# A change to a kernel

A Trainium2 kernel in Tile. Each change is traced through the code before it is run; then its result is given, and at the end why.

## The inputs

From the reference program:

~~~python
D_MODEL = 1024
BATCH = 1
SEQ = 2048
DEPTH = 2
N_MIXERS = 2
N_A_LAYERS = (DEPTH + 1) // 2
N_B_LAYERS = DEPTH // 2
BRANCH = D_MODEL
CONFORMER_K = 31
SHORT_K = 3
ALPHA = (2.0 * DEPTH) ** 0.25
BETA = (8.0 * DEPTH) ** -0.25
LN_EPS = 1e-5
kernel_name = "hybrid_conformer_shortconv_deepnorm_adaln"
_drawn_inputs = setup_inputs
def setup_inputs(seed: int = 0) -> dict:
    key = jax.random.key(seed)
    ks = jax.random.split(key, 20)
    d, e = D_MODEL, BRANCH
    f32 = jnp.float32
    nrm = lambda k, shape, s: jax.random.normal(k, shape, f32) * s
    return {
        "x": nrm(ks[0], (BATCH, SEQ, d), 1.0),
        "c": nrm(ks[1], (BATCH, d), 1.0),
        "ada_w": nrm(ks[2], (DEPTH, d, 3 * d), 0.5 * d ** -0.5),
        "ada_b": nrm(ks[3], (DEPTH, 3 * d), 0.01),
        "a_w_in": nrm(ks[4], (N_A_LAYERS, d, 3 * e), d ** -0.5),
        "a_b_in": nrm(ks[5], (N_A_LAYERS, 3 * e), 0.01),
        "a_conv_w": nrm(ks[6], (N_A_LAYERS, CONFORMER_K, e), CONFORMER_K ** -0.5),
        "a_conv_b": nrm(ks[7], (N_A_LAYERS, e), 0.01),
        "a_ln_g": 1.0 + nrm(ks[8], (N_A_LAYERS, e), 0.02),
        "a_ln_b": nrm(ks[9], (N_A_LAYERS, e), 0.01),
        "a_w_out": nrm(ks[10], (N_A_LAYERS, e, d), BETA * e ** -0.5),
        "a_b_out": nrm(ks[11], (N_A_LAYERS, d), 0.01),
        "b_w_in": nrm(ks[12], (N_B_LAYERS, d, 4 * e), d ** -0.5),
        "b_conv_w": nrm(ks[13], (N_B_LAYERS, SHORT_K, e), SHORT_K ** -0.5),
        "b_w_out": nrm(ks[14], (N_B_LAYERS, e, d), BETA * e ** -0.5),
        "post_ln_g": 1.0 + nrm(ks[15], (DEPTH, d), 0.02),
        "post_ln_b": nrm(ks[16], (DEPTH, d), 0.01),
    }
def setup_inputs(seed=0):
    import zlib
    import numpy as np
    out = dict(_drawn_inputs(seed))
    spreads = {}
    factors = {'ada_b': 8.0,
     'a_b_in': 8.0,
     'a_conv_b': 8.0,
     'a_ln_g': 8.0,
     'a_ln_b': 8.0,
     'a_b_out': 8.0,
     'post_ln_b': 4.099}
    for name, (base, spread) in spreads.items():
        noise = np.random.default_rng([zlib.crc32(name.encode()), seed]).standard_normal(out[name].shape)
        drawn = base * np.exp(spread * noise) if base else spread * noise
        out[name] = __import__('jax').numpy.asarray(drawn.astype(out[name].dtype))
    for name, factor in factors.items():
        out[name] = (out[name] * factor).astype(out[name].dtype)
    return out
~~~

## The kernel

This version passes the check below. Parts that the changes do not touch are left out, as marked.

~~~python
from collections import deque
from contextlib import ExitStack
import concourse.bass as bass
import concourse.tile as tile
from concourse import mybir
from concourse.masks import make_identity
from concourse._compat import with_exitstack
F32 = mybir.dt.float32
F32R = mybir.dt.float32r
AF = mybir.ActivationFunctionType
ALU = mybir.AluOpType
PSUM = bass.MemoryType.PSUM
DRAM = bass.MemoryType.DRAM
P = 128
D = 1024
S = 2048
K = D // P
KH = K // 2
T = 512
NT = T // P
NQ = S // T
KA = 31
KB = 3
HA = KA // 2
DEPTH = 2
# ... lines 26 to 34 stand in the diff
def hybrid_trunk(ctx, tc, x, c, ada_w, ada_b, a_w_in, a_b_in, a_conv_w, a_conv_b,
                 a_ln_g, a_ln_b, a_w_out, a_b_out, b_w_in, b_conv_w, b_w_out,
                 post_ln_g, post_ln_b, out):
    nc = tc.nc
    pool = lambda name, bufs=1, **kw: ctx.enter_context(tc.tile_pool(name=name, bufs=bufs, **kw))
    const = pool("const")
    dram = pool("dram", space=DRAM)
    sb = pool("sb")
    psum = pool("psum", space=PSUM)
    def st(tag, shape, name, dtype=F32):
        return sb.tile(shape, dtype, tag=tag, bufs=BUFS[tag], name=name)
    def bank(tag, name):
        return psum.tile([P, T], F32, tag=tag, bufs=BANKS[tag], name=name)
    chains = {}
    def load(dst, src, chain="w"):
        with ExitStack() as order:
            for key in {"w", chain}:
                if key in chains:
                    order.enter_context(tc.issue_after(chains[key]))
# ... lines 54 to 59 stand in the diff
    def transpose(*args):
        return tc.keep_in_program_order(nc.tensor.transpose(*args))
    clock = [0]
# ... lines 63 to 71 stand in the diff
        waiting[:] = [w for w in waiting if w[0] > clock[0]]
        for job in due:
            job()
    ident = const.tile([P, P], F32, name="ident")
    make_identity(nc, ident)
    ones = const.tile([P, P], F32, name="ones")
    nc.vector.memset(ones, 1.0)
# ... lines 79 to 82 left out
    col = {}
    cols = lambda v: v.rearrange("(j p) -> j p", p=P)
    first = [("c", cols(c[0]), K),
             ("ada_b0", cols(ada_b[0]), 3 * K)]
    second = [("ada_b1", cols(ada_b[1]), 3 * K),
# ... lines 88 to 91 left out
              ("wb", b_conv_w[0].rearrange("k (j p) -> (k j) p", p=P), KB * K)]
    wa = a_conv_w[0].rearrange("k (j p) -> (k j) p", p=P)
    half = KA * K // 2
    def place_columns(ct, g):
        o = 0
# ... lines 97 to 109 stand in the diff
            ct = const.tile([P, n], F32, name=f"cols{gi}")
        nc.vector.tensor_copy(ct, pt[:, :n])
        place_columns(ct, g)
    second_columns = const.tile([P, sum(r[2] for r in second)], F32, name="second_columns")
    place_columns(second_columns, second)
    load_columns(0, first)
    cond = const.tile([P, K], F32, name="cond")
# ... lines 117 to 126 stand in the diff
    h_dram = [dt_([P, 2, HA + S // 2], f"h_dram{e}") for e in range(K)]
    z_dram = dt_([NQ, K, P, T], "z_dram")
    acc_dram = dt_([NQ, K, P, T], "acc_dram")
    cc_dram = dt_([NQ, K, P, T], "cc_dram")
    x1_dram = dt_([NQ, NT, P, D], "x1_dram")
    gb_dram = dt_([2, P, T], "gb_dram")
# ... lines 133 to 141 stand in the diff
    def split(src, hi, lo, eng=None):
        nc.scalar.copy(hi, src)
        (eng or nc.gpsimd).tensor_tensor(lo, src, hi.bitcast(F32), op=ALU.subtract)
    def u_tile(src, name, eng=None):
        hi = st("u", [P, T], name + "h", F32R)
        lo = st("u", [P, T], name + "l", F32R)
# ... lines 148 to 168 stand in the diff
            U["b21"].append(u_tile(fs[1], name + "b21"))
    def u_second(U, f0, f1, name):
        (b11, b21), (b12, b22) = f0, f1
        tt = lambda o, a, b: nc.vector.tensor_tensor(o, a, b, op=ALU.subtract)
        with urgent():
            tt(b11, b12, b11)
# ... lines 175 to 186 stand in the diff
        def __init__(self, w, key, c0, c1, sc, U, before, after):
            self.w, self.key, self.c0, self.c1, self.sc = w, key, c0, c1, sc
            self.U, self.before, self.after = U, before, after
# ... lines 190 to 196 stand in the diff
            while p not in self.parts:
                next(self.gen)
            return self.parts[p]
        def make(self):
            if self.key in kept:
                for n, p in enumerate(PARTS):
                    wt = st("w", [P, 2, KH, P], f"w{self.name}_{p}", F32R)
                    load(wt.bitcast(F32), kept[self.key][n])
                    self.parts[p] = wt
                    yield
                return
            keep = kept[self.key] = dt_([7, P, 2, KH, P], f"kept{self.name}")
            raws = []
            for j, c in enumerate((self.c0, self.c1)):
                raw = st("raw", [P, K, P], f"raw{self.name}_{j}")
# ... lines 212 to 221 stand in the diff
                    src = a12
                elif p == 5:
                    tt(s, a21, a22, op=ALU.add)
# ... lines 225 to 239 stand in the diff
        BLOCK = {1: "b11", 2: "b21", 3: "b22", 4: "t4", 5: "t1", 6: "t2", 7: "t3"}
# ... lines 241 to 247 stand in the diff
            start, stop = first and i == 0, i == KH - 1
            matmul(ps, wt[:, 0, i], uh, start=start, stop=False,
                             skip_group_check=not first)
            matmul(ps, wt[:, 0, i], ul, start=False, stop=False,
                             skip_group_check=not first)
            matmul(ps, wt[:, 1, i], uh, start=False, stop=stop,
                             skip_group_check=not first)
        def evacuate(self, p):
            t, bk = self.t, self.banks
            scale, bias0, bias1 = self.before
# ... lines 258 to 266 stand in the diff
                else:
                    nc.vector.scalar_tensor_tensor(out=t[key], in0=bk[b], scalar=scale, in1=t[key],
                                                   op0=ALU.mult, op1=ALU.add)
            with urgent():
                if p == 1:
                    snap("c11", "x", scale, bias0)
# ... lines 273 to 282 left out
                elif p == 7:
                    add("c22", "x", 1.0)
                    self.after(self, "c22")
                else:
                    self.after(self, "c21")
    def product(pair, p, ks=range(KH)):
        for i in ks:
            pair.mm(p, i)
            if i == KH - 1:
# ... lines 292 to 302 stand in the diff
    ab0 = const.tile([P, 2, K], F32, name="ab0")
    nc.vector.tensor_copy(ab0[:, 0], col["ada_b0"][:, :K])
# ... lines 305 to 323 stand in the diff
                                        ab0[:, m, 2 * i:2 * i + 2], op=ALU.add)
    sh1 = const.tile([P, K], F32, name="sh1")
    sc1 = const.tile([P, K], F32, name="sc1")
    def ada_sum(l, m, h, res):
        o = m * D + h * T
        acc = res[l, m, h] = st("uf", [P, T], f"ada{l}_{m}_{h}")
        for kk in range(0, K, 2):
            raw = st("raw", [P, 2, T], f"adaw{l}_{m}_{h}_{kk}")
            load(raw, ada_w[l, kk * P:(kk + 2) * P, o:o + T].rearrange("(j p) n -> p j n", p=P),
                 "back")
            for j in range(2):
                nc.scalar.activation(raw[:, j], raw[:, j], AF.Identity,
                                     scale=cond[:, kk + j:kk + j + 1])
            if kk == 0:
                nc.gpsimd.tensor_tensor(acc, raw[:, 0], raw[:, 1], op=ALU.add)
            else:
                for j in range(2):
                    nc.gpsimd.tensor_tensor(acc, acc, raw[:, j], op=ALU.add)
            yield
    def modulation_b(m, h, acc):
        mod = (sh1, sc1)[m]
        pm = bank("tp", f"pmb{m}_{h}")
# ... lines 346 to 351 left out
    def fold_gate(l, h, w_out, acc, bias=None):
        sl = slice(h * T, (h + 1) * T)
        grow = st("uf", [P, T], f"grow{l}_{h}")
        load(grow, ada_b[l:l + 1, 2 * D + h * T:2 * D + (h + 1) * T].broadcast_to([P, T]), "back")
        pg = bank("tp", f"pg{l}_{h}")
        matmul(pg, ones, acc, start=True, stop=True)
        nc.vector.tensor_tensor(grow, pg, grow, op=ALU.add)
        nc.gpsimd.tensor_scalar(grow, grow, 1.0 / ALPHA, None, op0=ALU.mult)
        if bias is not None:
# ... lines 361 to 374 stand in the diff
    stats = {}
    carry = const.tile([P, K], F32, name="carry")
    nc.gpsimd.memset(carry, 0.0)
    negb = const.tile([P, K], F32, name="negb")
    def conv_a(e, sc):
        R = HA + 1
        tiles = {}
        even = lambda r: tiles["h"][:, 0, r:r + T]
        odd = lambda r: tiles["h"][:, 1, r + 1:r + 1 + T]
        both = lambda r: tiles["xs"][:, r:r + T]
        name = f"{sc}_{e}"
        def mac(out, src, w, acc, op=ALU.add):
# ... lines 387 to 400 left out
            xs = tiles["xs"] = st("xs", [P, HA + T], f"xs{name}")
# ... lines 402 to 438 left out
        order = [odds.popleft(), odds.popleft()]
# ... lines 440 to 454 left out
    held = [False]
    def statistics(e, q, acc):
# ... lines 457 to 462 left out
        pt = bank("tp", f"pl{q}_{e}")
        for t in range(NT):
            transpose(pt[:, t * P:(t + 1) * P], acc[:, t * P:(t + 1) * P], ident)
        with urgent():
            for t in range(NT):
                nc.vector.bn_stats(stats[q][:, t, e, :], pt[:, t * P:(t + 1) * P])
    def conv_steps(n):
        for _ in range(min(n, len(todo))):
            todo.popleft()()
    w_in_a, w_in_b = a_w_in[0], b_w_in[0]
    half_b = const.tile([P, 2, K], F32, name="half_b")
# ... lines 474 to 492 stand in the diff
        return after
    def after_zz(e, sc):
        def after(pair, key):
            t = pair.t
# ... lines 497 to 507 stand in the diff
        res = []
        for e in range(K):
            res.append(Pair(w_in_a, ("a", e), e * P, D + e * P, sc, U,
                            (0.5, half_b[:, 0, e:e + 1], None), after_ag(e, sc)))
            if e % 2:
                f = e - 1
                res.append(Pair(w_in_a, ("z", f), 2 * D + f * P, 2 * D + e * P, sc, U,
                                (1.0, bias(2, f), bias(2, e)), after_zz(f, sc)))
# ... lines 516 to 521 stand in the diff
        with urgent():
            for t in range(NT):
                nc.vector.bn_aggr(mv[:, :, t], stats[q][:, t])
            nc.gpsimd.tensor_scalar(sb_[:, 1], mv[:, 1], EPS, None, op0=ALU.add)
            nc.gpsimd.tensor_tensor(sb_[:, 0], sb_[:, 1], mhalf.broadcast_to([P, NT]), op=ALU.pow)
            nc.vector.scalar_tensor_tensor(out=sb_[:, 1], in0=mv[:, 0], scalar=-1.0, in1=sb_[:, 0],
                                           op0=ALU.mult, op1=ALU.mult)
        rows = []
        for i in range(2):
            pt = bank("tp", f"pb{q}_{i}")
# ... lines 532 to 537 left out
        for e in range(K):
            v = st("uf", [P, T], f"v{q}_{e}")
            load(v, acc_dram[q, e], "n")
            zz = st("uf", [P, T], f"zz{q}_{e}")
            load(zz, z_dram[q, e], "n")
            with urgent():
                nc.vector.tensor_tensor(v, rows[0], v, op=ALU.mult)
                nc.vector.tensor_tensor(v, rows[1], v, op=ALU.add)
                nc.scalar.activation(v, v, AF.Silu, scale=col["ln_g"][:, e:e + 1],
# ... lines 547 to 552 stand in the diff
        for e in range(K):
            v = st("uf", [P, T], f"vb{q}_{e}")
            load(v, cc_dram[q, e], "n")
            with urgent():
                gs.append(u_tile(v, f"gb{q}_{e}", nc.vector if e % 2 else nc.gpsimd))
    def row_tiles(name, src):
# ... lines 559 to 564 left out
    def out_rows(q, l):
        wide = lambda ap: (lambda h: ap[:, h * T:(h + 1) * T].broadcast_to([P, T]))
        rows = [row_tiles(f"g{l}_{q}", wide(post_ln_g[l:l + 1, :])),
                row_tiles(f"b{l}_{q}", wide(post_ln_b[l:l + 1, :]))]
        if l == 0:
            rows.append(row_tiles(f"gb{q}", lambda h: gb_dram[h]))
        return rows
    def mixer_out(q, l, gs, rows, fs=None):
# ... lines 573 to 575 left out
        src, dst = ((ends[0], mid), (mid, ends[1]))[l]
        rts, s6s, late_ = {}, [], deque()
        def residual(t, h):
# ... lines 579 to 583 left out
            if h == 0:
                s6s.append(const.tile([P, 2, 6], F32, tag="s6o", bufs=5, name=f"s6{l}_{q}_{t}"))
        def finish(t, rs, mv):
            eng = nc.gpsimd if l == 0 else nc.vector
            nb = const.tile([P, 1], F32, tag="nb", bufs=6, name=f"nb{l}_{q}_{t}")
            nc.vector.scalar_tensor_tensor(out=nb, in0=mv[:, 0:1], scalar=-1.0, in1=rs,
                                           op0=ALU.mult, op1=ALU.mult)
            for h in range(2):
                r = rts[t, h]
                eng = nc.gpsimd if (t + h) % 2 else nc.vector
                nc.scalar.activation(r, r, AF.Identity, scale=rs, bias=nb)
                eng.tensor_tensor(r, r, g[h], op=ALU.mult)
# ... lines 596 to 602 stand in the diff
                for j in range(4):
                    transpose(pt[:, j * P:(j + 1) * P], rts[t, h][:, j * P:(j + 1) * P], ident)
                with urgent():
                    for j in range(4):
                        k = h * 4 + j
                        nc.scalar.activation(fs[k][:, t * P:(t + 1) * P],
                                             pt[:, j * P:(j + 1) * P], AF.Identity,
                                             scale=sc1[:, k:k + 1], bias=sh1[:, k:k + 1])
# ... lines 611 to 625 left out
        for h in range(2):
# ... lines 627 to 631 left out
            for group in ks:
# ... lines 633 to 635 left out
                for t in range(NT):
# ... lines 637 to 644 left out
                    if len(group) > 1:
                        yield
                if h == 0 and group[0] >= 4:
                    residual(group[0] - 4, 1)
                if len(group) == 1:
# ... lines 650 to 656 stand in the diff
            for hf in range(2):
                nc.gpsimd.tensor_copy(hbs[hf][:, :1], halo_b[:, hf, e:e + 1])
                nc.gpsimd.tensor_copy(halo_b[:, hf, e:e + 1], hbs[hf][:, T:T + 1])
            for hf in range(2):
                views = [hbs[hf][:, 1:1 + T], hbs[1 - hf][:, hf:hf + T], hbs[hf][:, :T]]
                cc = cc_tiles[e, sc, hf] = st("ta", [P, T + 1], f"cc{pair.name}_{hf}")[:, :T]
                nc.scalar.activation(cc, views[0], AF.Identity, scale=wbc(2))
# ... lines 664 to 669 stand in the diff
                hb = t["hb1"] = st("ta", [P, T + 1], f"hb1{pair.name}")
                nc.gpsimd.tensor_tensor(hb[:, 1:], t["c12"], t["c22"], op=ALU.mult)
            elif key == "c21":
                hb = st("ta", [P, T + 1], f"hb0{pair.name}")
                nc.vector.tensor_tensor(hb[:, 1:], pair.banks["x"], t["c11"], op=ALU.mult)
                conv(pair, (hb, t["hb1"]))
        return after
    def after_zb(e, sc):
        def after(pair, key):
# ... lines 679 to 691 stand in the diff
            if key == "c22":
                gate(1, t["c22"], nc.gpsimd)
            if key == "c21":
                gate(0, pair.banks["x"], nc.vector)
                done(0)
            if key in ("c12", "c22") and {"c12", "c22"} <= seen:
                done(1)
        return after
    def pairs_b(sc, U):
        res = []
        for e in range(K):
            res.append(Pair(w_in_b, ("c", e), D + e * P, 2 * D + e * P, sc, U,
                            (1.0, None, None), after_cv(e, sc)))
            res.append(Pair(w_in_b, ("b", e), 3 * D + e * P, e * P, sc, U,
                            (1.0, None, None), after_zb(e, sc)))
        return res
    US = {(l, sc): {n: [] for n in UN} for l in range(2) for sc in range(2)}
    col1 = lambda t: (lambda k: t[:, k:k + 1])
    gs = {(l, q): [] for l in range(2) for q in range(NQ)}
    wanted = deque((e, sc) for sc in range(2) for e in range(K))
    def queue_convs():
        while wanted and all(wanted[0] + (hf,) in windows for hf in range(2)):
            conv_a(*wanted.popleft())
    def u_parts(U, f0, f1, name):
        u_first(U, f0, name)
# ... lines 717 to 755 stand in the diff
    def background_b():
        res = {}
        for h in range(2):
            for _ in ada_sum(1, 2, h, res):
                yield
                yield
        for h in range(2):
            for _ in fold_gate(1, h, b_w_out[0], res[1, 2, h]):
# ... lines 764 to 786 stand in the diff
    def begin_out(q, l, rows):
        if l == 0:
            fu[q] = [st("u", [P, T], f"ub{q}_{k}") for k in range(K)]
        outs[l, q] = mixer_out(q, l, gs[l, q], rows, fu.get(q))
        next(outs[l, q])
    def wait(n, gen):
        for _ in range(n):
            yield
        yield from gen
    def run_out(l, q, *beside):
        for _ in outs[l, q]:
            tick(RATE["o"], *beside)
        for gen in beside:
            for _ in gen:
                pass
    def join_first(sc):
        for i in range(KH):
# ... lines 804 to 866 stand in the diff
def kernel(**inputs):
    import numpy as _np
    import concourse.bacc as _bacc
    import concourse.tile as _tile
    from concourse import mybir as _mybir
    from concourse.bass_utils import run_bass_kernel_spmd as _run
    nc = _bacc.Bacc("TRN2", target_bir_lowering=False, num_devices=1)
    arrays, args = {}, []
    for name in _INS:
# ... lines 876 to 879 left out
        args.append(nc.dram_tensor(f"in_{name}_dram", a.shape, _mybir.dt.from_np(a.dtype),
                                   kind="ExternalInput").ap())
    args.append(nc.dram_tensor("out_0_dram", (S, D), F32, kind="ExternalOutput").ap())
# ... lines 883 to 886 left out
~~~

## The check

Each version is built for the chip and then run in the instruction-level simulator with its race detector on. The run must end, and the outputs must be finite and agree with the reference within bounds. A version can fail by a data race, a semaphore race, a deadlock, NaN or inf, wrong values, a read of memory that it has not written, or a refusal by the build. The simulator fills memory that was never written with NaN and refuses most reads of bytes that still belong to an earlier tile. Tile gives a tile its slot at its first write; tiles of one tag take their slots in the order in which the code first writes them, while other ready work may be reordered; a deadlock over slots is found when the kernel is built.

## Change 1, to the kernel above

~~~diff
--- before.py
+++ after.py
@@ -26,9 +26,9 @@
 ALPHA = (2.0 * DEPTH) ** 0.25
 EPS = 1e-5
 BOOST = 100000
-BUFS = dict(u=56, raw=4, s=1, w=5, ta=8, hin=2, xs=1, pt=1, acc=3, tv=2, uf=6)
+BUFS = dict(u=56, raw=4, s=1, w=5, ta=8, hin=1, xk=2, xs=1, pt=1, acc=3, tv=2, uf=6)
 BANKS = dict(mm=4, tp=2, conv=2)
-RATE = dict(a=3, b=3, o=1)
+RATE = dict(a=3.2, b=3.4, o=1)
 LAG = 8
 LEAD = 3
 @with_exitstack
@@ -54,6 +54,19 @@
             chains[chain] = nc.sync.dma_start(dst, src).ins
     def store(dst, src):
         nc.sync.dma_start(dst, src)
+    late = []
+    def store_late(dst, src, then=None):
+        late.append((dst, src, then))
+    def flush(after=None):
+        with ExitStack() as order:
+            if after is not None:
+                order.enter_context(tc.issue_after(after.ins))
+            for dst, src, _ in late:
+                nc.scalar.dma_start(dst, src)
+        for *_, then in late:
+            if then is not None:
+                then()
+        late.clear()
     urgent = lambda: tc.high_priority(offset=BOOST)
     def matmul(*args, **kw):
         return tc.keep_in_program_order(nc.tensor.matmul(*args, **kw))
@@ -63,9 +76,12 @@
     waiting = []
     def defer(ticks, job):
         waiting.append((clock[0] + ticks, job))
+    due_taps = [0.0]
     def tick(taps, *gens):
         clock[0] += 1
-        conv_steps(taps)
+        due_taps[0] += taps
+        conv_steps(int(due_taps[0]))
+        due_taps[0] -= int(due_taps[0])
         for gen in gens:
             next(gen, None)
         due = [job for at, job in waiting if at <= clock[0]]
@@ -97,13 +113,17 @@
         for key, ap, m in g:
             col[key] = ct[:, o:o + m]
             o += m
-    def load_columns(gi, g, ct=None):
-        n = sum(r[2] for r in g)
-        rt = st("uf", [P, P], f"rt{gi}")
+    rows_in = {}
+    def load_rows(gi, g):
+        rt = st("acc", [P, P], f"rt{gi}")
         o = 0
         for key, ap, m in g:
             load(rt[o:o + m, :], ap)
             o += m
+        return rt
+    def load_columns(gi, g, ct=None):
+        n = sum(r[2] for r in g)
+        rt = rows_in.pop(gi) if gi in rows_in else load_rows(gi, g)
         pt = bank("conv", f"ptc{gi}")
         transpose(pt[:, :n], rt[:n, :], ident[:n, :n])
         if ct is None:
@@ -117,10 +137,12 @@
     nc.scalar.activation(cond, col["c"], AF.Silu)
     w1 = const.tile([P, KA, K], F32, name="w1")
     w2 = const.tile([P, HA + 1, K], F32, name="w2")
+    taps_1 = [("wa0", wa[:half], half)]
+    taps_2 = [("wa1", wa[half:], KA * K - half)]
     def tap_tables():
         flat = w1.rearrange("p k e -> p (k e)")
-        load_columns(2, [("wa0", wa[:half], half)], flat[:, :half])
-        load_columns(3, [("wa1", wa[half:], KA * K - half)], flat[:, half:])
+        load_columns(2, taps_1, flat[:, :half])
+        load_columns(3, taps_2, flat[:, half:])
         nc.vector.tensor_copy(w2[:, 0], w1[:, 0])
         nc.vector.tensor_tensor(w2[:, 1:], w1[:, 2::2], w1[:, 1::2], op=ALU.add)
     dt_ = lambda shape, name: dram.tile(shape, F32, name=name)
@@ -133,9 +155,10 @@
     w_dram = [dt_([2, K, P, 2, T], f"w_dram{l}") for l in range(2)]
     zero = const.tile([P, HA], F32, name="zero")
     nc.gpsimd.memset(zero, 0.0)
-    for e in range(K):
-        for hf in range(2):
-            store(h_dram[e][:, hf, :HA], zero)
+    def zero_windows():
+        for e in range(K):
+            for hf in range(2):
+                store(h_dram[e][:, hf, :HA], zero)
     quarters = lambda ap: ap.rearrange("(s m two) d -> s two m d", s=2, two=2)
     def rows_of(ap, q, t):
         return quarters(ap)[q // 2, q % 2][t * P:(t + 1) * P]
@@ -148,21 +171,19 @@
         split(src, hi, lo, eng)
         return hi, lo
     UN = ("b11", "b21", "t1", "t2", "b22", "t3", "t4")
-    def u_half(src, sc, hf, i, su, bu, name):
-        xk = st("raw", [P, NT, 2, P], f"xk{name}{hf}_{i}")
-        load(xk, quarters(src)[sc, hf][:, 2 * i * P:(2 * i + 2) * P]
-             .rearrange("(t p) (b j) -> p t b j", p=P, b=2), "u")
-        fs = []
-        for b in range(2):
-            k = 2 * i + b
-            pt = bank("tp", f"ptx{name}{hf}_{k}")
-            for t in range(NT):
-                transpose(pt[:, t * P:(t + 1) * P], xk[:, t, b, :], ident)
-            f = st("uf", [P, T], f"uf{name}{hf}_{k}")
-            with urgent():
-                nc.scalar.activation(f, pt, AF.Identity, scale=su(k), bias=bu(k))
-            fs.append(f)
-        return fs
+    def u_columns(xk, hf, k, su, bu, name):
+        pt = bank("tp", f"ptx{name}{hf}_{k}")
+        for t in range(NT):
+            transpose(pt[:, t * P:(t + 1) * P], xk[:, t], ident)
+        f = st("uf", [P, T], f"uf{name}{hf}_{k}")
+        with urgent():
+            nc.scalar.activation(f, pt, AF.Identity, scale=su(k), bias=bu(k))
+        return f
+    def u_block(src, sc, hf, k, su, bu, name, tag):
+        xk = st(tag, [P, NT, P], f"xk{name}{hf}_{k}")
+        load(xk, quarters(src)[sc, hf][:, k * P:(k + 1) * P]
+             .rearrange("(t p) j -> p t j", p=P), "u")
+        return u_columns(xk, hf, k, su, bu, name)
     def u_first(U, fs, name):
         with urgent():
             U["b11"].append(u_tile(fs[0], name + "b11"))
@@ -175,12 +196,33 @@
             U["t1"].append(u_tile(b11, name + "t1", nc.vector))
             U["b22"].append(u_tile(b22, name + "b22"))
             tt(b11, b22, b11)
-            U["t2"].append(u_tile(b11, name + "t2", nc.vector))
+            U["t2"].append(u_tile(b11, name + "t2"))
             tt(b12, b22, b12)
             U["t3"].append(u_tile(b12, name + "t3"))
             t4 = st("uf", [P, T], f"{name}t4")
             tt(t4, b21, b11)
             U["t4"].append(u_tile(t4, name + "t4", nc.vector))
+    def u_stages(U, f0s, f1s, name):
+        tt = lambda o, a, b: nc.vector.tensor_tensor(o, a, b, op=ALU.subtract)
+        pairs = [(*f0, *f1) for f0, f1 in zip(f0s, f1s)]
+        eng = lambda i: nc.vector if i % 2 else nc.gpsimd
+        def add(key, i, src):
+            U[key].append(u_tile(src, f"{name}{i}{key}", eng(i)))
+        with urgent():
+            for i, (b11, b21, b12, b22) in enumerate(pairs):
+                tt(b11, b12, b11)
+                add("t1", i, b11)
+            for i, (b11, b21, b12, b22) in enumerate(pairs):
+                tt(b11, b22, b11)
+                add("t2", i, b11)
+            for i, (b11, b21, b12, b22) in enumerate(pairs):
+                add("b22", i, b22)
+            for i, (b11, b21, b12, b22) in enumerate(pairs):
+                tt(b12, b22, b12)
+                add("t3", i, b12)
+            for i, (b11, b21, b12, b22) in enumerate(pairs):
+                tt(b11, b21, b11)
+                add("t4", i, b11)
     kept = {}
     PARTS = (1, 2, 5, 6, 3, 7, 4)
     class Pair:
@@ -190,7 +232,8 @@
             self.name = f"{key[0]}{key[1]}_{sc}"
             self.parts, self.t, self.banks = {}, {}, {}
             self.gen = None
-            self.adds = nc.gpsimd
+            self.adds = (nc.gpsimd, nc.gpsimd)
+            self.tags = dict(x="mm", y="mm", z="mm")
         def part(self, p):
             if self.gen is None:
                 self.gen = self.make()
@@ -212,10 +255,11 @@
                 load(raw, self.w[:, c:c + P].rearrange("(k p) j -> p k j", p=P))
                 raws.append(raw.rearrange("p (i b) j -> p b i j", b=2))
             a11, a12, a21, a22 = raws[0][:, 0], raws[0][:, 1], raws[1][:, 0], raws[1][:, 1]
-            s = st("s", [P, KH, P], f"s{self.name}")
-            tt = self.adds.tensor_tensor
+            tt, tt2 = (eng.tensor_tensor for eng in self.adds)
             for n, p in enumerate(PARTS):
-                src = s
+                if p == 5:
+                    s = st("s", [P, KH, P], f"s{self.name}")
+                src = s if p in (5, 6, 3) else None
                 if p == 1:
                     src = a11
                 elif p == 2:
@@ -225,15 +269,15 @@
                 elif p == 6:
                     tt(s, s, a11, op=ALU.subtract)
                 elif p == 3:
-                    tt(s, a12, s, op=ALU.subtract)
+                    tt2(s, a12, s, op=ALU.subtract)
                 elif p == 7:
-                    tt(a11, a11, a21, op=ALU.subtract)
+                    tt2(a11, a11, a21, op=ALU.subtract)
                     src = a11
                 else:
                     src = a22
                 wt = st("w", [P, 2, KH, P], f"w{self.name}_{p}", F32R)
                 split(src, wt[:, 0], wt[:, 1])
-                store(keep[n], wt.bitcast(F32))
+                store_late(keep[n], wt.bitcast(F32))
                 self.parts[p] = wt
                 yield
         BANK = {1: "x", 6: "x", 7: "x", 4: "x", 2: "y", 5: "z", 3: "z"}
@@ -241,7 +285,7 @@
         def mm(self, p, i):
             b = self.BANK[p]
             if b not in self.banks:
-                self.banks[b] = bank("mm", f"p{b}{self.name}")
+                self.banks[b] = bank(self.tags[b], f"p{b}{self.name}")
             ps, wt = self.banks[b], self.part(p)
             uh, ul = self.U[self.BLOCK[p]][i]
             first = p in (1, 2, 5)
@@ -258,9 +302,10 @@
             def snap(key, b, scale, bias):
                 t[key] = st("ta", [P, T], f"{key}{self.name}")
                 if bias is None:
-                    nc.scalar.copy(t[key], bk[b])
+                    done = nc.scalar.copy(t[key], bk[b])
                 else:
-                    nc.scalar.activation(t[key], bk[b], AF.Identity, scale=scale, bias=bias)
+                    done = nc.scalar.activation(t[key], bk[b], AF.Identity, scale=scale, bias=bias)
+                flush(done)
             def add(key, b, scale):
                 if scale == 1.0:
                     nc.vector.tensor_tensor(t[key], bk[b], t[key], op=ALU.add)
@@ -292,11 +337,11 @@
                 pair.evacuate(p)
     def order_of(n, first=0):
         seq = []
-        for p in range(first, n - 1):
-            last = p + 1 == n - 1
-            seq += [(p, 3), (p + 1, 1), (p, 7), (p + 1, 2), (p + 1, 5)]
-            seq += [(p + 1, 6), (p, 4)] if last else [(p, 4), (p + 1, 6)]
-        return seq + [(n - 1, 7), (n - 1, 3), (n - 1, 4)]
+        for p in range(first, n - 3):
+            seq += [(p, 3), (p + 1, 1), (p, 7), (p + 1, 2), (p + 1, 5), (p, 4), (p + 1, 6)]
+        c, a, b = n - 3, n - 2, n - 1
+        return seq + [(c, 3), (a, 1), (c, 7), (b, 1), (c, 4)] + [
+            (p, r) for r in (2, 5, 6, 3, 7, 4) for p in (a, b)]
     mod0 = const.tile([P, KH, 2, 2], F32, name="mod0")
     su0 = lambda k: mod0[:, k // 2, 1, k % 2:k % 2 + 1]
     bu0 = lambda k: mod0[:, k // 2, 0, k % 2:k % 2 + 1]
@@ -305,19 +350,26 @@
     nc.vector.tensor_scalar(ab0[:, 1], col["ada_b0"][:, K:2 * K], 1.0, None, op0=ALU.add)
     def modulation_a(i):
         pm = bank("conv", f"pm{i}")
+        raws = []
+        for j in range(K):
+            raw = st("u", [P, 2, 2 * P], f"adak{i}_{j}")
+            load(raw, ada_w[0, j * P:(j + 1) * P, :2 * D].rearrange("p (m d) -> p m d", m=2)
+                 [:, :, 2 * i * P:(2 * i + 2) * P])
+            raws.append(raw)
+        acc = raws[0]
+        with urgent():
+            nc.vector.tensor_scalar(acc, acc, cond[:, :1], None, op0=ALU.mult)
+            for j in range(1, 4):
+                nc.vector.scalar_tensor_tensor(out=acc, in0=raws[j], scalar=cond[:, j:j + 1],
+                                               in1=acc, op0=ALU.mult, op1=ALU.add)
         for m in range(2):
-            raws = []
-            for jj in range(4):
-                raw = st("u", [P, 2, 2 * P], f"adak{i}_{m}_{jj}")
-                load(raw, ada_w[0, jj * 2 * P:(jj + 1) * 2 * P,
-                                m * D + 2 * i * P:m * D + (2 * i + 2) * P]
-                     .rearrange("(j p) n -> p j n", p=P))
-                raws.append(raw)
             for b in range(2):
                 o = m * 2 + b
-                for j in range(K):
-                    matmul(pm[:, o:o + 1], raws[j // 2][:, j % 2, b * P:(b + 1) * P],
-                                     cond[:, j:j + 1], start=(j == 0), stop=(j == K - 1))
+                for j in range(4, K):
+                    matmul(pm[:, o:o + 1], raws[j][:, m, b * P:(b + 1) * P],
+                           cond[:, j:j + 1], start=(j == 4), stop=False)
+                matmul(pm[:, o:o + 1], acc[:, m, b * P:(b + 1) * P], ones[:, :1],
+                       start=False, stop=True)
         with urgent():
             for m in range(2):
                 nc.vector.tensor_tensor(mod0[:, i, m], pm[:, 2 * m:2 * m + 2],
@@ -361,14 +413,14 @@
             row = st("uf", [P, T], f"gb{l}_{h}")
             load(row, bias[0:1, sl].broadcast_to([P, T]), "back")
             nc.gpsimd.tensor_tensor(row, row, grow, op=ALU.mult)
-            store(gb_dram[h], row)
+            store_late(gb_dram[h], row)
         for k in range(K):
             w = st("raw", [P, 2, T], f"wf{l}_{h}_{k}")
             load(w[:, 1], w_out[k * P:(k + 1) * P, sl], "back")
             nc.gpsimd.tensor_tensor(w[:, 1], w[:, 1], grow, op=ALU.mult)
             wr = w.bitcast(F32R)
             split(w[:, 1], wr[:, 0], wr[:, 1])
-            store(w_dram[l][h, k], w)
+            store_late(w_dram[l][h, k], w)
             yield
     todo = deque()
     ready = {}
@@ -474,19 +526,19 @@
     windows = set()
     def after_ag(e, sc):
         def window(pair, key, hf):
-            store(h_dram[e][:, hf, HA + sc * T:HA + (sc + 1) * T], pair.t[key])
-            windows.add((e, sc, hf))
+            store_late(h_dram[e][:, hf, HA + sc * T:HA + (sc + 1) * T], pair.t[key],
+                       lambda: windows.add((e, sc, hf)))
         def after(pair, key):
             t = pair.t
             hb = half_b[:, 1, e:e + 1]
             if key == "c22":
-                nc.scalar.activation(t["c22"], t["c22"], AF.Tanh, scale=0.5, bias=hb)
+                flush(nc.scalar.activation(t["c22"], t["c22"], AF.Tanh, scale=0.5, bias=hb))
                 nc.vector.scalar_tensor_tensor(out=t["c22"], in0=t["c22"], scalar=1.0, in1=t["c12"],
                                                op0=ALU.add, op1=ALU.mult)
                 window(pair, "c22", 1)
             elif key == "c21":
                 t["c21"] = st("ta", [P, T], f"c21{pair.name}")
-                nc.scalar.activation(t["c21"], pair.banks["x"], AF.Tanh, scale=0.5, bias=hb)
+                flush(nc.scalar.activation(t["c21"], pair.banks["x"], AF.Tanh, scale=0.5, bias=hb))
                 nc.vector.scalar_tensor_tensor(out=t["c21"], in0=t["c21"], scalar=1.0, in1=t["c11"],
                                                op0=ALU.add, op1=ALU.mult)
                 window(pair, "c21", 0)
@@ -497,11 +549,11 @@
             hf = int(key in ("c12", "c22"))
             if key == "c21":
                 t["c21"] = st("ta", [P, T], f"c21{pair.name}")
-                nc.scalar.activation(t["c21"], pair.banks["x"], AF.Silu,
-                                     bias=col["b_in"][:, 2 * K + e + 1:2 * K + e + 2])
+                flush(nc.scalar.activation(t["c21"], pair.banks["x"], AF.Silu,
+                                           bias=col["b_in"][:, 2 * K + e + 1:2 * K + e + 2]))
             else:
-                nc.scalar.activation(t[key], t[key], AF.Silu)
-            store(z_dram[sc * 2 + hf, e + int(key in ("c21", "c22"))], t[key])
+                flush(nc.scalar.activation(t[key], t[key], AF.Silu))
+            store_late(z_dram[sc * 2 + hf, e + int(key in ("c21", "c22"))], t[key])
         return after
     def pairs_a(sc, U):
         bias = lambda m, e: col["b_in"][:, m * K + e:m * K + e + 1]
@@ -516,6 +568,7 @@
         return res
     def a_norm(q, gs):
         assert emitted[q] == K
+        flush()
         held[0] = True
         mv = const.tile([P, 2, NT], F32, tag="mvn", bufs=2, name=f"mv{q}")
         sb_ = const.tile([P, 2, NT], F32, tag="sbn", bufs=2, name=f"sb{q}")
@@ -547,6 +600,8 @@
                                      bias=col["ln_b"][:, e:e + 1])
                 nc.vector.tensor_tensor(v, v, zz, op=ALU.mult)
                 gs.append(u_tile(v, f"ga{q}_{e}"))
+            yield
+        for n in range(6):
             yield
         held[0] = False
     def b_gate(q, gs):
@@ -596,7 +651,7 @@
                 eng.tensor_tensor(r, r, b[h], op=ALU.add)
                 store(dst(t)[:, h * T:(h + 1) * T], r)
             if l == 0:
-                defer(4 if q % 2 else 6, lambda: columns(t))
+                defer(5 if q % 2 else 9, lambda: columns(t))
         def columns(t):
             for h in range(2):
                 pt = bank("tp", f"ptx{q}_{t}_{h}")
@@ -650,7 +705,7 @@
                     yield
     halo_b = const.tile([P, 2, K], F32, name="halo_b")
     nc.gpsimd.memset(halo_b, 0.0)
-    cc_tiles = {}
+    cc_tiles, gates = {}, {}
     def after_cv(e, sc):
         wbc = lambda k: col["wb"][:, k * K + e:k * K + e + 1]
         def conv(pair, hbs):
@@ -664,6 +719,8 @@
                 for k in (1, 0):
                     nc.vector.scalar_tensor_tensor(out=cc, in0=views[2 - k], scalar=wbc(k),
                                                    in1=cc, op0=ALU.mult, op1=ALU.add)
+            for job in gates.pop((e, sc), ()):
+                job()
         def after(pair, key):
             t = pair.t
             if key == "c22":
@@ -679,13 +736,20 @@
             t = pair.t
             seen = t.setdefault("seen", set())
             seen.add(key)
+            def once_there(job):
+                if (e, sc, 1) in cc_tiles:
+                    job()
+                else:
+                    gates.setdefault((e, sc), []).append(job)
             def gate(hf, src, eng):
-                cc = cc_tiles[e, sc, hf]
-                eng.tensor_tensor(cc, src, cc, op=ALU.mult)
+                def job():
+                    cc = cc_tiles[e, sc, hf]
+                    eng.tensor_tensor(cc, src, cc, op=ALU.mult)
+                once_there(job)
             def done(hf):
-                store(cc_dram[sc * 2 + hf, e], cc_tiles[e, sc, hf])
+                once_there(lambda: store_late(cc_dram[sc * 2 + hf, e], cc_tiles[e, sc, hf]))
             if key in ("c11", "c12"):
-                nc.scalar.activation(t[key], t[key], AF.Silu)
+                flush(nc.scalar.activation(t[key], t[key], AF.Silu))
             if key == "c12":
                 gate(0, t["c11"], nc.gpsimd)
                 gate(1, t["c12"], nc.gpsimd)
@@ -717,39 +781,53 @@
         u_second(U, f0, f1, name)
     pa = [pairs_a(sc, US[0, sc]) for sc in range(2)]
     n_a = len(pa[0])
+    early = ((0, 1), (0, 2), (0, 5), (1, 1))
+    def first_products(pairs, ks):
+        for k in ks:
+            for p, r in early:
+                product(pairs[p], r, [k])
     for i in range(KH + 1):
         if i < KH:
+            if i == 2:
+                rows_in[1] = load_rows(1, second)
+            if i == 3:
+                rows_in[2] = load_rows(2, taps_1)
+                rows_in[3] = load_rows(3, taps_2)
             modulation_a(i)
-            f0 = u_half(x, 0, 0, i, su0, bu0, "ua0")
-            f1 = u_half(x, 0, 1, i, su0, bu0, "ua0")
-            u_parts(US[0, 0], f0, f1, f"ua0{i}")
+            fs = [[u_block(x, 0, hf, 2 * i + b, su0, bu0, "ua0", "ta") for b in range(2)]
+                  for hf in range(2)]
+            u_parts(US[0, 0], *fs, f"ua0{i}")
         if i == 0:
             for p in (1, 2, 5):
                 pa[0][0].part(p)
-        if i == 2:
+        if i == 3:
             load_columns(1, second, second_columns)
             nc.vector.tensor_scalar(half_b[:, 0], col["b_in"][:, :K], 0.5, None, op0=ALU.mult)
             nc.vector.tensor_scalar(half_b[:, 1], col["b_in"][:, K:2 * K], 0.5, None,
                                     op0=ALU.mult)
             nc.vector.tensor_scalar(negb, col["conv_b"], -1.0, None, op0=ALU.mult)
-        if i == 3:
+        if i == 4:
             tap_tables()
+            zero_windows()
         if i:
-            for p in (1, 2, 5):
-                product(pa[0][0], p, [i - 1])
+            first_products(pa[0], [i - 1])
+    def slowly(gen):
+        for _ in gen:
+            yield
+            yield
     def background(res):
         w = a_w_out[0]
-        yield from ada_sum(0, 2, 0, res)
-        yield from ada_sum(0, 2, 1, res)
-        yield from ada_sum(1, 0, 0, res)
+        yield from slowly(ada_sum(0, 2, 0, res))
+        yield from slowly(ada_sum(0, 2, 1, res))
+        yield from slowly(ada_sum(1, 0, 0, res))
         yield from fold_gate(0, 0, w, res[0, 2, 0], a_b_out)
-        yield from ada_sum(1, 0, 1, res)
+        yield from slowly(ada_sum(1, 0, 1, res))
         modulation_b(0, 0, res[1, 0, 0])
         yield from fold_gate(0, 1, w, res[0, 2, 1], a_b_out)
         modulation_b(0, 1, res[1, 0, 1])
-        yield from ada_sum(1, 1, 0, res)
-        yield from ada_sum(1, 1, 1, res)
-        for n in range(10):
+        yield from slowly(ada_sum(1, 1, 0, res))
+        yield from slowly(ada_sum(1, 1, 1, res))
+        for n in range(5):
             yield
         modulation_b(1, 0, res[1, 1, 0])
         modulation_b(1, 1, res[1, 1, 1])
@@ -764,23 +842,38 @@
                 yield
                 yield
                 yield
+    def second_u():
+        for i in range(KH):
+            f0, f1 = [], []
+            for b in range(2):
+                for hf, fs in ((0, f0), (1, f1)):
+                    fs.append(u_block(x, 1, hf, 2 * i + b, su0, bu0, "ua1", "xk"))
+                    if hf == 0 or b == 0:
+                        yield
+            u_parts(US[0, 1], f0, f1, f"ua1{i}")
+            yield
     back = background({})
+    late_a, late_b = n_a - 2, n_a - 1
+    moves = {(late_b, 2): 2, (late_a, 5): 2, (late_b, 5): 1, (late_a, 6): 1, (late_b, 6): 2,
+             (late_a, 3): 1, (late_b, 3): 1, (late_a, 7): 1, (late_b, 7): 1, (late_a, 4): 2,
+             (late_b, 4): 2}
     head = [(0, 6)]
-    for p, r in head + order_of(n_a):
-        l = n_a - 1
-        if p == l and r in (3, 4):
-            product(pa[1][0], 1, [0 if r == 3 else 1])
-            product(pa[1][0], 2, [0 if r == 3 else 1])
+    order_a = [at for at in head + order_of(n_a) if at not in early]
+    coming = second_u()
+    for p, r in order_a:
         product(pa[0][p], r)
-        step = {(l, 1): 0, (l, 6): 1, (l, 3): 2, (l, 4): 3}.get((p, r))
-        if step is not None:
-            f0 = u_half(x, 1, 0, step, su0, bu0, "ua1")
-            f1 = u_half(x, 1, 1, step, su0, bu0, "ua1")
-            u_parts(US[0, 1], f0, f1, f"ua1{step}")
+        for n in range(moves.get((p, r), 0)):
+            next(coming)
+        if (p, r) in ((late_b, 3), (late_a, 4)):
+            k = 0 if r == 3 else 1
+            product(pa[1][0], 1, [k])
+            product(pa[1][0], 2, [k])
         queue_convs()
-        tick(RATE["a"])
-    for r, ks in ((5, (0, 1)), (1, (2,)), (2, (2,)), (5, (2,)), (1, (3,)), (2, (3,)), (5, (3,))):
-        product(pa[1][0], r, ks)
+        tick(1 if (p, r) in moves else RATE["a"])
+    flush()
+    product(pa[1][0], 5, [0, 1])
+    product(pa[1][1], 1, [0, 1])
+    first_products(pa[1], [2, 3])
     norms = {q: a_norm(q, gs[0, q]) for q in range(NQ)}
     fu = {}
     outs = {}
@@ -804,63 +897,68 @@
             u_first(US[1, sc], fu[2 * sc][2 * i:2 * i + 2], f"ub{sc}{i}")
             yield
     def join(sc):
-        for i in range(KH):
-            f0, f1 = (fu[2 * sc + h][2 * i:2 * i + 2] for h in range(2))
-            u_second(US[1, sc], f0, f1, f"ub{sc}{i}")
+        halves = [[fu[2 * sc + h][2 * i:2 * i + 2] for i in range(KH)] for h in range(2)]
+        u_stages(US[1, sc], *halves, f"ub{sc}")
     def need(q):
         while emitted[q] < K:
             tick(4)
-    l = n_a - 1
-    for p, r in head + order_of(n_a):
-        if (p, r) == (l, 5):
-            rows = out_rows(0, 0)
-            begin_out(0, 0, rows)
-        product(pa[1][p], r)
-        queue_convs()
-        normed = p == l and r in (5, 6, 7, 3, 4) or (p, r) == (l - 1, 4)
-        tick(RATE["a"], back, *([norms[0]] if normed else ()))
-    for gen in (norms[0], back):
-        for _ in gen:
-            pass
+    def ending(pairs, order, rate, q, *beside):
+        a, b = len(pairs) - 2, len(pairs) - 1
+        gens = list(beside)
+        for p, r in order:
+            if (p, r) == (b, 5):
+                rows = out_rows(q, 0)
+            if (p, r) == (a, 6):
+                need(q)
+                gens.append(norms[q])
+            product(pairs[p], r)
+            queue_convs()
+            tick(rate, *gens)
+        for gen in gens:
+            for _ in gen:
+                pass
+        flush()
+        begin_out(q, 0, rows)
+        return rows
+    rows = ending(pa[1], order_a, RATE["a"], 0, back)
     need(1)
     run_out(0, 0, wait(3, norms[1]))
     begin_out(1, 0, rows)
     run_out(0, 1, wait(7, join_first(0)))
-    pb = pairs_b(0, US[1, 0])
-    n_b = len(pb)
-    start = [(0, 1), (0, 2), (1, 1), (1, 2), (0, 5), (0, 6), (0, 3), (0, 7), (1, 5), (0, 4), (1, 6)]
-    for pair in pb[n_b // 2:]:
-        pair.adds = nc.vector
-    back = background_b()
-    for n, (p, r) in enumerate(start + order_of(n_b, 1)):
-        if n == 4:
-            join(0)
-        product(pb[p], r)
-        tick(RATE["b"], *([back] if n > 8 else ()))
-    for _ in back:
-        pass
-    need(2)
-    begin_out(0, 1, out_rows(0, 1))
-    b_gate(0, gs[1, 0])
-    run_out(1, 0, wait(3, norms[2]))
+    start = [(0, 1), (0, 2), (1, 1), (1, 2), (2, 1), (2, 2), (0, 5), (0, 6), (0, 3), (0, 7),
+             (1, 5), (0, 4), (1, 6)]
+    pb = [pairs_b(sc, US[1, sc]) for sc in range(2)]
+    n_b = len(pb[0])
+    order_b = start + [at for at in order_of(n_b, 1) if at not in start]
+    for sc in range(2):
+        pb[sc][2].tags["y"] = "tp"
+    def with_join(sc, order):
+        for n, at in enumerate(order):
+            if n == 5:
+                join(sc)
+            yield at
+    for pair in pb[0]:
+        pair.adds = (nc.vector, nc.gpsimd)
+    rows = ending(pb[0], with_join(0, order_b), RATE["b"], 2)
     need(3)
-    rows = out_rows(2, 0)
-    begin_out(2, 0, rows)
     run_out(0, 2, wait(3, norms[3]))
     begin_out(3, 0, rows)
-    b_gate(1, gs[1, 1])
     run_out(0, 3, wait(7, join_first(1)))
-    begin_out(1, 1, out_rows(1, 1))
-    run_out(1, 1)
-    join(1)
-    pb = pairs_b(1, US[1, 1])
-    for p, r in start + order_of(n_b, 1):
-        product(pb[p], r)
-        tick(0)
-    rows = out_rows(2, 1)
-    for q in (2, 3):
+    back = background_b()
+    for n, (p, r) in enumerate(with_join(1, order_b)):
+        if (p, r) == (n_b - 1, 5):
+            rows = out_rows(0, 1)
+        if (p, r) == (n_b - 1, 6):
+            for _ in back:
+                pass
+            b_gate(0, gs[1, 0])
+        product(pb[1][p], r)
+        tick(0, *([back] if n > 8 else ()))
+    flush()
+    for q in range(NQ):
         begin_out(q, 1, rows)
-        b_gate(q, gs[1, q])
+        if q:
+            b_gate(q, gs[1, q])
         run_out(1, q)
 _INS = ["x", "c", "ada_w", "ada_b", "a_w_in", "a_b_in", "a_conv_w", "a_conv_b", "a_ln_g", "a_ln_b",
         "a_w_out", "a_b_out", "b_w_in", "b_conv_w", "b_w_out", "post_ln_g", "post_ln_b"]
~~~

### Trace

1. Hunks, in order.
- `BUFS`: `hin` 2→1, new `xk=2`; `raw=4`, `w=5`, `s=1` are unchanged. `RATE` becomes fractional.
- `store_late`/`flush`: stores are queued, then issued on the scalar queue.
- `tick`: a fractional tap counter.
- `load_rows`: `rt` moves from tag `uf` to tag `acc`.
- `zero_windows`: the zero stores become a function, called later.
- `u_half` becomes `u_block`/`u_columns`, tags `ta` or `xk`. `u_stages` is new.
- `Pair`: `adds` is a pair of engines, `tags` names a PSUM tag per bank, `s` is made at part 5.
- `evacuate`: `snap` calls `flush(done)`.
- `order_of`: a new tail over pairs c, a, b.
- `modulation_a`: half of the K sum moves to VectorE, eight `u` tiles per i.
- `after_*`: late stores; `gates` delays the B gating.
- `a_norm`: a flush and six more yields. `defer` counts change.
- Main program: `early`, `second_u`, `moves`, `ending`, a new `start` with pair 2, `pb[sc][2].tags["y"] = "tp"`.

2. Space. `xk` is [P, 4, 128] fp32 = 2048 B, two slots = 4096 B. One `hin` slot goes; its shape is in left-out lines, so the total cannot be formed. It holds a window pair of at least 2·512·4 = 4096 B, judging by `tiles["h"][:, 1, r + 1:r + 1 + T]`, so growth is nil or negative.

3. `acc`, 3 slots. rt0 is transposed and freed first. rt1 loads at i=2, rt2 and rt3 at i=3: three live tiles, three slots. Their transposes at i=3 and i=4 need none of that tag. Row counts are 124 (`KA * K // 2`) for each tap half, within 128.

4. `tick(3.2)`: the counter gives 3, 3, 3, 3, 4; `int()` feeds `range`, which is legal.

5. Is data read from DRAM before a late store is issued? `windows.add` runs only inside `flush`, after `nc.scalar.dma_start`, and `queue_convs` asks for both halves. `kept` parts are loaded in the next sc; `flush()` stands after the first `order_a` loop. Only pair 0 of sc 1 is asked for earlier, and its parts were queued and flushed by many `snap` calls by then. `zero_windows()` runs at i=4, before any conversion. `z_dram` and `acc_dram` are read by `a_norm`, which opens with `flush()`. These close.

6. `late` holds source tiles until flushed. The store is emitted by the next `flush`; the slot of a `w` tile must wait for it. Each pair snaps several times, so at most a few parts stay queued. Example: part (0,7) stored late, then (1,1)'s evacuation or the next activation flushes. Whether a `w` slot chain can wrap here is best tested at the densest place, step 9.

7. `modulation_a`: PSUM column `o` gets `start=(j == 4)` and then `stop=True` on the `acc` matmul with `ones[:, :1]`. Each column group is finished before the next `start`. The Trainium skill's PSUM page says the start flag clears bits, not data, across the bank, so finished columns keep their sums. `acc` is written by four VectorE ops over raws 0 to 3, matmuls use 4 to 7: all eight terms once.

8. Tail of `order_of`, n=12: c=9, a=10, b=11. Code order: (9,3), (10,1), (9,7), (11,1), (9,4). Does (11,1) fit `raw=4`? Live: raw9_0, raw9_1, raw10_0, raw10_1. raw9_0 carries a11 and a12, last read by part 7, which is before (11,1), so raw11_0 gets its slot. raw11_1 needs raw9_1, whose last reader is part 4 (`src = a22`), written after (11,1). But w11_1 is split from `a11`, in raw11_0 alone. So w11_1 is written, w9_4 follows, raw9_1 is released, and the raw11_1 load goes. No cycle. PSUM `mm`: x8,x9,y9,z9; x10 takes y9 and x11 takes x8; y10 and y11 take z9 and x9; z10 and z11 take y10 and y11 after their adds. That fits too, given that part 2 is evacuated to `c11` in left-out lines.

9. The same question for B's `start`: (0,1), (0,2), (1,1), (1,2), (2,1), (2,2), (0,5), (0,6), (0,3), (0,7), (1,5), (0,4), (1,6). With sc 0 the keys are ("c",0), ("b",0), ("c",1), none in `kept`, so `make` loads two `raw` tiles per pair.
- (0,1): raw0_0, raw0_1, then w0_1. (0,2): w0_2.
- (1,1): raw1_0, raw1_1, then w1_1. (1,2): w1_2. All four `raw` slots are held.
- (2,1): `for j, c in enumerate((self.c0, self.c1))` asks for raw2_0 and raw2_1. Nothing is free.

10. What frees a slot? raw0_0 is still read by part 6 (`tt(s, s, a11`), part 3 (`tt2(s, a12, s`) and part 7 (`tt2(a11, a11, a21`, then `split(src, ...)` into w0_7). raw0_1 is read up to part 4. Pair 1's raws are read by its parts 5 to 4, later still. So the earliest release follows the split that writes w0_7.

11. Can w0_7 be written first, as reordered ready work? Tag `w` is first written in code order: w0_1, w0_2, w1_1, w1_2, w2_1, w2_2, w0_5, w0_6, w0_3, w0_7. w2_1 is first written by `nc.scalar.copy(hi, src)` with src = a11 of raw2_0. Hence w0_7 waits for w2_1, w2_1 for the raw2_0 load, the load for a `raw` slot, the slot for the last reader of raw0_0, and that reader writes w0_7. The cycle is closed. Unlike step 8, the reader that frees raw0_0 stands after the new pair's part 1.

12. Does anything break the cycle? `raw` stays at 4 in the new `BUFS`. No line calls `part` on a B pair beforehand. The old `start` opened only pairs 0 and 1, four raws exactly. `pb[sc][2].tags["y"] = "tp"` relieves PSUM only, and `s` made at part 5 relieves the sums only. For sc 1 the kept path needs no raws, so only sc 0 is hit.

13. Remaining places, briefly. PSUM in that start: x0,y0,x1,y1 fill `mm`; x2 takes y0, y2 goes to `tp`, z0 takes y1; that fits. `join(sc)` runs at n == 5, after (2,1), and t blocks are appended before (0,5) needs `t1`. `once_there` runs gates after both `cc` tiles exist. `begin_out` follows the completed norm generator. No competing fault there.

14. The only fault found is the slot cycle between tags `raw` and `w` at the first B product of pair 2. It depends on no timing: the four raws are held and first-write order in `w` fixes the rest. The build's slot allocation should find it before any value is computed, so the forecast is a deadlock.

Verdict before the run: it deadlocks (chance of passing: 10 in 100).

### Result

The version deadlocked.

~~~text
DeadlockException: Deadlock detected!
Tile sz6_0_2578 (needed by I-2579, InstTensorTensor from kernel.py::268) is waiting for a slot of tag 's' of pool 'sb' (bufs=1); all of that tag's slots are held by sa7_0_2504.
Tile xkua10_3_2665 (needed by I-2666, InstDMACopy from kernel.py::54) is waiting for a slot of tag 'xk' of pool 'sb' (bufs=2); all of that tag's slots are held by xkua10_2_2598, xkua11_2_2627.
Tile pt0_6_3863 (needed by I-3864, InstTensorCopy from kernel.py::461) is waiting for a slot of tag 'pt' of pool 'sb' (bufs=1); all of that tag's slots are held by pt0_5_3455.
Tile acc00_5_3476 (needed by I-3477, InstTensorScalarPtr from kernel.py::466) is waiting for a slot of tag 'acc' of pool 'sb' (bufs=3); all of that tag's slots are held by acc00_4_3091, acc10_3_2342, acc10_4_3209.
Tile xs0_6_3614 (needed by I-3615, InstTensorTensor from kernel.py::454) is waiting for a slot of tag 'xs' of pool 'sb' (bufs=1); all of that tag's slots are held by xs0_5_3247.
Tile pcb0_6_3604 (needed by I-3605, InstActivation from kernel.py::446) is waiting for a slot of tag 'conv' of pool 'psum' (bufs=2); all of that tag's slots are held by pca0_5_3236, pcd0_5_3480.
If the tiles on a line above must be live at the same time, raise bufs= for their tag or give some of them another tag.
  line 981, in kernel: with _tile.TileContext(nc, schedule_with_timeline_sim=True) as tc:
~~~

## Why change 1 failed

Another version passed the same check. Against the failing version (the hunks that bear on the fault; 5 others are left out):

~~~diff
--- before.py
+++ after.py
@@ -249,15 +252,16 @@
                     yield
                 return
             keep = kept[self.key] = dt_([7, P, 2, KH, P], f"kept{self.name}")
-            raws = []
-            for j, c in enumerate((self.c0, self.c1)):
+            def blocks(j, c):
                 raw = st("raw", [P, K, P], f"raw{self.name}_{j}")
                 load(raw, self.w[:, c:c + P].rearrange("(k p) j -> p k j", p=P))
-                raws.append(raw.rearrange("p (i b) j -> p b i j", b=2))
-            a11, a12, a21, a22 = raws[0][:, 0], raws[0][:, 1], raws[1][:, 0], raws[1][:, 1]
+                raw = raw.rearrange("p (i b) j -> p b i j", b=2)
+                return raw[:, 0], raw[:, 1]
+            a11, a12 = blocks(0, self.c0)
             tt, tt2 = (eng.tensor_tensor for eng in self.adds)
             for n, p in enumerate(PARTS):
                 if p == 5:
+                    a21, a22 = blocks(1, self.c1)
                     s = st("s", [P, KH, P], f"s{self.name}")
                 src = s if p in (5, 6, 3) else None
                 if p == 1:
@@ -341,7 +345,8 @@
             seq += [(p, 3), (p + 1, 1), (p, 7), (p + 1, 2), (p + 1, 5), (p, 4), (p + 1, 6)]
         c, a, b = n - 3, n - 2, n - 1
         return seq + [(c, 3), (a, 1), (c, 7), (b, 1), (c, 4)] + [
-            (p, r) for r in (2, 5, 6, 3, 7, 4) for p in (a, b)]
+            (a, 2), (b, 2), (a, 5), (a, 6), (a, 3), (b, 5), (b, 6), (b, 3),
+            (a, 7), (b, 7), (a, 4), (b, 4)]
     mod0 = const.tile([P, KH, 2, 2], F32, name="mod0")
     su0 = lambda k: mod0[:, k // 2, 1, k % 2:k % 2 + 1]
     bu0 = lambda k: mod0[:, k // 2, 0, k % 2:k % 2 + 1]
~~~

The build's first line names the cycle: `sz6_0` waits for the one slot of tag `s`, held by `sa7_0`. `pairs_a` gives twelve pairs, so in the new tail a is a7 (index 10) and b is z6 (index 11). `(p, r) for r in (2, 5, 6, 3, 7, 4) for p in (a, b)` emits (a,5), (b,5), (a,6), (b,6), (a,3), (b,3). Each pair takes its `s` at part 5 and last reads it at part 3, when `split(src, wt[:, 0], wt[:, 1])` fills the part 3 weights.

The rule, from the stated check: tiles of one tag are first written in code order. In tag `w` the order is a7_5, z6_5, a7_6, z6_6, a7_3. The z6_5 weights are split from `sz6_0`; `sz6_0` needs `sa7_0` released; that needs the splits of a7_6 and a7_3, which come behind z6_5. With `s=1` no order of ready work escapes. The lines for `xk`, `pt`, `acc`, `xs` and `conv` are likely work stuck behind this.

The repair's tail, `(a, 5), (a, 6), (a, 3), (b, 5), (b, 6), (b, 3)`, ends a7's use of `s` before z6 begins. That cures the cycle.

On a chip. The build stops while the instructions are being ordered, so no program exists and nothing reaches a chip.

The trace in hindsight. It reached the outcome by a wrong cause. Steps 9 to 11 decided it, on tag `raw` in B's `start`; the message names `s` in the first A pass, earlier in the code. Step 8 walked that very tail for `raw` and PSUM and never counted `s`.

Step 14, "The only fault found is the slot cycle between tags `raw` and `w`", with the deadlock put "at the first B product of pair 2": the build reports `sz6_0` waiting on `sa7_0`.

The `raw` cycle follows from the printed code, six tiles wanted for four slots, but was not run separately. The passing version lacks it: `a21, a22 = blocks(1, self.c1)` at part 5 leaves raw0_0, raw1_0, raw2_0 and raw0_1. Steps 2 and 8 rested partly on left-out lines. The example in step 6 has the order wrong: (1,1) stands before (0,7) both in A, where it is in `early`, and in B's `start`, so its evacuation cannot flush the late store of part (0,7); a later `flush` must. That slip did not decide the forecast.

To carry over. When a change interleaves two generators that share a one-slot tag, walk that tag from first write to last reader against the code order of every other tag they write, here `s` against `w`. Do this for each reordered sequence, and continue past the first tag that fits.
